# A change to a kernel

A Trainium2 kernel in raw Bass. Each change is traced through the code before it is run; then its result is given, and at the end why.

## The inputs

From the reference program:

~~~python
D_MODEL = 1024
BATCH = 1
SEQ = 256
DEPTH = 1
MIX_WIDTH = D_MODEL
PLE_DIM = 256
DA_WIDTH = MIX_WIDTH // 2
DA_HEADS = 4
DA_V_DIM = DA_WIDTH // DA_HEADS
DA_HEAD_DIM = DA_V_DIM // 2
ROT_DIM = DA_HEAD_DIM // 4
ROPE_THETA = 500000.0
Q_BLOCK = 128
HG_WIDTH = MIX_WIDTH - DA_WIDTH
HG_HEADS = 4
HG_KEY_DIM = HG_WIDTH // HG_HEADS
HG_VAL_DIM = HG_WIDTH // HG_HEADS
CHUNK = 64
D_FF = 2816
CONV_WIDTH = 3
EPS = 1e-6
IN_SPLIT_SIZES = (
    DA_HEADS * 2 * DA_HEAD_DIM,
    DA_HEADS * 2 * DA_HEAD_DIM,
    DA_HEADS * DA_V_DIM,
    HG_HEADS * HG_KEY_DIM,
    HG_HEADS * HG_KEY_DIM,
    HG_HEADS * HG_KEY_DIM,
    HG_HEADS * HG_VAL_DIM,
    HG_HEADS * HG_VAL_DIM,
)
IN_COLS = sum(IN_SPLIT_SIZES)
IN_SPLIT_POINTS = tuple(int(c) for c in np.cumsum(IN_SPLIT_SIZES)[:-1])
HEAD_DIM = 64
FOX_HEADS = 8
DSA_HEADS = 8
IDX_HEADS = 8
IDX_DIM = 32
TOPK_MAX = 256
ROPE_FRACTION = 4
N_SUBLAYERS = 3
NORM_EPS = 1e-6
FOX_WIDTH = FOX_HEADS * HEAD_DIM
def setup_inputs(seed=0):
    out = dict(first_inputs(seed))
    for name, value in second_inputs(seed + 1).items():
        if name != "x":
            out[name + "_2"] = value
    return out
def setup_inputs(seed=0):
    import zlib
    import numpy as np
    out = dict(_drawn_inputs(seed))
    spreads = {}
    factors = {'lam_q1': 8.0,
     'lam_k2': 2.871,
     'hg_lb_gamma': 3.599,
     'hg_norm_g': 2.838,
     'ffn_conv_b': 5.91,
     'norm_ple_g': 7.328,
     'ada_b_2': 3.561,
     'norm_g_2': 4.03,
     'fox_f_bias_2': 64.0,
     'fox_qk_g_2': 8.0,
     'dsa_qk_g_2': 8.0}
    for name, (base, spread) in spreads.items():
        noise = np.random.default_rng([zlib.crc32(name.encode()), seed]).standard_normal(out[name].shape)
        drawn = base * np.exp(spread * noise) if base else spread * noise
        out[name] = jnp.asarray(drawn.astype(out[name].dtype))
    for name, factor in factors.items():
        out[name] = (out[name] * factor).astype(out[name].dtype)
    return out
~~~

## The kernel

This version passes the check below. Parts that the changes do not touch are left out, as marked.

~~~python
from contextlib import ExitStack
import numpy as np
import concourse.bass as bass
from concourse import mybir
ALU = mybir.AluOpType
ACT = mybir.ActivationFunctionType
F32 = mybir.dt.float32
F32R = mybir.dt.float32r
I32 = mybir.dt.int32
AXX = mybir.AxisListType.X
P = 128
S = 256
TT = S // P
D = 1024
KT = D // P
FF = 2816
FSTEP = FF // 256
# ... lines 18 to 24 left out
THETA = 500000.0
IN1, OUT1, FFN1, PLE, PGATE = 0, 16, 20, 53, 54
FFN2, IN2, BRANCH, OUT2, FFN3, CHUNKS = 58, 91, 110, 114, 118, 151
# ... lines 28 to 52 left out
def constants():
# ... lines 54 to 59 left out
    for name, period, half in (("rotA", 64, 8), ("rotI", 32, 4)):
        for m in range(P):
            if m % period < half:
                part(name)[m + half, m] = -1.0
            elif m % period < 2 * half:
# ... lines 65 to 72 left out
    f_a = np.float32(THETA) ** (-np.arange(8, dtype=np.float32) / np.float32(8))
    f_i = np.float32(THETA) ** (-np.arange(0, 8, 2, dtype=np.float32) / np.float32(8))
    for m in range(P):
        if m % 64 < 16:
            part("freq")[m, 0] = f_a[m % 8]
# ... lines 78 to 80 left out
def two_blocks(nc, A, out):
    with ExitStack() as ctx:
# ... lines 83 to 87 left out
        def sem(name):
            if name not in sems:
                sems[name] = ctx.enter_context(nc.semaphore(name))
            return sems[name]
# ... lines 92 to 98 left out
        oh = sb("oh", [KT, S], F32R)
# ... lines 100 to 137 left out
        psW = psX[:, 0:3, :]
# ... lines 139 to 186 left out
        f_t, f_g, f_a = take(2, S), take(2, S), take(2, S)
# ... lines 188 to 213 left out
        def _(sp):
# ... lines 215 to 221 left out
            def rows2(b, w, r0):
                rows = slice(r0, r0 + 256) if isinstance(r0, int) else bass.ds(r0, 256)
                return [(kview(raw[b % 3], 2), w[rows, :].rearrange("(k p) n -> p k n", p=P))]
            def coldyn(b, w, c0):
                if isinstance(c0, int):
# ... lines 227 to 265 left out
                load(OUT1 + j, cols(OUT1 + j, A["w_out"][0], 256 * j))
            adaw = A["ada_w_2"][0].rearrange("(k p) n -> p k n", p=P)
            def ada_unit(u):
                if not (isinstance(u, int) and u == 0):
                    sp.wait_ge(sem("ada0_used"), u)
                c0 = 256 * u if isinstance(u, int) else bass.ds(256 * u, 256)
                src = adaw[:, :, 256 * u:256 * u + 256] if isinstance(u, int) else adaw[:, :, c0]
                sp.dma_start(kview(adar[0], KT), src).then_inc(sem("ada0_loaded"), 16)
            def ada_group(g, r):
                if r == 0:
                    sp.wait_ge(sem("ada0_used"), ADA_UNITS + g)
                elif not (isinstance(g, int) and g == 0):
                    sp.wait_ge(sem("ada1_used"), g)
                c0 = 256 * ADA_UNITS + 512 * g
                src = adaw[:, 4 * r:4 * r + 4, c0:c0 + 512] if isinstance(g, int) else adaw[:, 4 * r:4 * r + 4, bass.ds(c0, 512)]
                sp.dma_start(kview(adar[r], 4), src).then_inc(sem(f"ada{r}_loaded"), 16)
            def ffn(b, w1, w3, w2, ada):
                load(b, cols(b, w1, 0))
                load(b + 1, cols(b + 1, w3, 0))
                if ada:
                    ada(0, 0)
                def step(i):
                    for n, chunk in enumerate((coldyn(b + 2, w1, 256 * i + 256), coldyn(b + 3, w3, 256 * i + 256),
                                               rows2(b + 4, w2, 256 * i))):
                        load(b + 2 + n, chunk, i)
                        if ada:
                            ada(i, n + 1)
                if ada:
                    step(0)
                    step(1)
                with sp.Fori(2 if ada else 0, FSTEP - 2) as i:
                    step(i)
                step(FSTEP - 2)
                load(b + 32, rows2(b + 32, w2, 256 * (FSTEP - 1)))
            sp.wait_ge(sem("x_ready"), 3)
            def units(i, n):
                if n == 2 and not (isinstance(i, int) and i < 2):
                    ada_unit(i - 1)
            def groups(i, n):
                if isinstance(i, int) and i == 0:
                    if n < 3:
                        ada_unit(11 + n)
                    else:
                        ada_group(0, 0)
                elif n == 2 and not (isinstance(i, int) and i == 1):
                    ada_group(i - 1, 0)
                    ada_group(i - 1, 1)
            ada_unit(0)
            ffn(FFN1, A["w_ffn_gate"][0], A["w_ffn_up"][0], A["w_ffn_down"][0], units)
            load(PLE, [(kview(raw[PLE % 3], 2), A["w_ple"][0].rearrange("(k p) n -> p k n", p=P))])
            ada_unit(9)
            for j in range(4):
                load(PGATE + j, cols(PGATE + j, A["w_ple_gate"][0], 256 * j))
                if j == 2:
                    ada_unit(10)
            ada_group(0, 1)
            ffn(FFN2, *(A[f"ffn1_{w}_2"][0] for w in ("w1", "w3", "w2")), groups)
            for g in (9, 10):
                ada_group(g, 0)
                ada_group(g, 1)
            wi = A["w_in_2"][0]
            for j, (what, c0) in enumerate(IN2_COLS):
                n = IN2 + j
                if what == "misc":
                    load(n, [(kview(raw[n % 3], KT)[:, :, at:at + w], chunk_src(wi, c, w)) for at, c, w in MISC[c0]])
                else:
                    load(n, cols(n, wi, c0))
            for j in range(4):
                w = A["w_br_fox_2" if j % 2 == 0 else "w_br_dsa_2"][0]
                load(BRANCH + j, [(kview(raw[(BRANCH + j) % 3], 4), chunk_src(w, 512 * (j // 2), 512))])
            for j in range(4):
                load(OUT2 + j, cols(OUT2 + j, A["w_out_2"][0], 256 * j))
            ffn(FFN3, *(A[f"ffn2_{w}_2"][0] for w in ("w1", "w3", "w2")), None)
            o_v = out[0].rearrange("(t p) d -> p t d", p=P)
            for t in range(TT):
                sp.wait_ge(sem("out_ready"), t + 1)
                sp.dma_start(o_v[:, t, :], xtok[:, t, :]).then_inc(sem("stored"), 16)
            sp.wait_ge(sem("stored"), 32)
        def raw_count(b, i=0):
            extra = sum(len(MISC[m]) - 1 for m in range(2) if b >= IN2 + 6 + m and (b - IN2 - 6 - m) % 3 == 0)
            return 16 * (b // 3 + 1 + extra) + 16 * i
        @block.scalar
        def _(act):
            a_ = nc.scalar
            def hi(b, i=0):
                if isinstance(i, int) and b + 3 * i >= CHUNKS:
                    return
                act.wait_ge(sem(f"raw{b % 3}"), raw_count(b, i))
                if b >= RING:
                    act.wait_ge(sem("wt_used"), b - 2 + 3 * i)
                a_.copy(whi[b % 3][:, :], raw[b % 3][:, :]).then_inc(sem("hi_ready"), 1)
            def norm(m, need, p, shift):
                act.wait_ge(sem("x_ready"), need)
                for half in range(2):
                    v = slice(4 * half, 4 * half + 4)
                    a_.activation(nb[:, v, :], xT[:, v, :], ACT.Square).then_inc(sem("sq_ready"), 1)
                act.wait_ge(sem("mean_ready"), m + 1)
                a_.activation(rootv[:, :], psS[:, 0:S], ACT.Sqrt, bias=eps).then_inc(sem("root_ready"), 1)
                if p is None:
                    return
                for k in range(KT):
                    act.wait_ge(sem("hs_ready"), KT * p + k + 1)
                    a_.activation(hh[:, k, :], nb[:, k, :], ACT.Identity,
# ... lines 369 to 371 left out
            a_.copy(xT[:, 4:8, :], accv[:, 4:8, :]).then_inc(sem("x_copy"), 1)
            hi(0)
            hi(1)
            norm(0, 2, 0, lambda k: zero)
            act.wait_ge(sem("p_tr"), 1)
            a_.copy(pTh[:, :, :], psW[:, 2, :].rearrange("p (k s) -> p k s", k=2)).then_inc(sem("p_hi"), 1)
# ... lines 378 to 383 left out
            a_.activation(condT, colB("c", 0, 8), ACT.Silu).then_inc(sem("act_set"), 1)
# ... lines 385 to 388 left out
            for j, (what, c0) in enumerate(IN1_COLS):
                hi(IN1 + j + 2)
                bank = psW[:, j % 3, :]
                half = (j % 2) * 2
                two = bank.rearrange("p (a s) -> p a s", a=2)
                act.wait_ge(sem("wt_used"), IN1 + j + 1)
# ... lines 395 to 400 left out
                elif what == "g":
                    a_.activation(gT[:, half:half + 2, :], two, ACT.Sigmoid).then_inc(sem("gsig_ready"), 1)
                elif what == "hv":
                    a_.copy(hvt[:, :, (j % 2) * 256:(j % 2) * 256 + 256], two).then_inc(sem("in1_read_act"), 1)
                elif what in ("dq", "dk"):
                    a_.copy((qT if what == "dq" else kT)[:, half:half + 2, :], two).then_inc(sem("in1_read_act"), 1)
                elif what == "dv":
                    a_.copy(dvt[:, :, (j % 2) * 256:(j % 2) * 256 + 256], two).then_inc(sem("in1_read_act"), 1)
# ... lines 409 to 412 left out
                a_.activation(lf[:, d, :], lf[:, d, :], ACT.Ln, bias=lb[:, d:d + 1],
                              scale=omlb[:, d:d + 1]).then_inc(sem("lf_ready"), 1)
            for n in range(len(LEVELS) + 1):
                act.wait_ge(sem("lev_diff"), n + 1)
                a_.activation(qk[n % 2], qk[n % 2], ACT.Exp).then_inc(sem("lev_exp"), 1)
            def head_norm(tag, src, step, o_ready, per_half):
                for half in range(2):
                    act.wait_ge(sem(o_ready), per_half * (half + 1))
                    a_.activation(hn_sq[:, 2 * half:2 * half + 2, :], src(half), ACT.Square).then_inc(sem(f"{tag}_sq"), 1)
                for half in range(2):
                    act.wait_ge(sem(f"{tag}_mean"), half + 1)
                    a_.activation(hn_rt[:, 2 * half:2 * half + 2, :], psA[:, half, :].rearrange("p (a s) -> p a s", a=2),
                                  ACT.Sqrt, bias=eps).then_inc(sem(f"{tag}_root"), 1)
                for half in range(2):
                    act.wait_ge(sem(f"{tag}_of"), half + 1)
                    at = step + 2 * half
                    a_.copy(oh[:, at:at + 2, :], hn_of[:, 2 * half:2 * half + 2, :]).then_inc(sem(f"{tag}_ohi"), 1)
            head_norm("hg", lambda h: psW[:, h, :].rearrange("p (a s) -> p a s", a=2), 4, "hg_o", 1)
            for n in range(8):
                h, qt = n // 2, n % 2
                act.wait_ge(sem("da_max"), n + 1)
                if n >= 2:
                    act.wait_ge(sem("da_pt"), n - 1)
                for m in range(2):
                    a_.activation(da_p[n % 2][:, m, :], psX[:, 2 * (n % 2) + m, 0:256], ACT.Exp,
                                  bias=da_s[:, 16 + 2 * n + m:17 + 2 * n + m], scale=0.125,
                                  accum_out=da_s[:, 32 + 2 * n + m:33 + 2 * n + m]).then_inc(sem("da_exp"), 1)
                act.wait_ge(sem("da_pt"), n + 1)
                if h >= 2:
                    act.wait_ge(sem("da_oh"), h - 1)
                a_.copy(da_w[h % 2][:, :, P * qt:P * qt + P],
                        psA[:, n % 2, 0:256].rearrange("p (k q) -> p k q", k=2)).then_inc(sem("da_wt"), 1)
# ... lines 445 to 483 stand in the diff
                hi(PGATE + j + 2)
                act.wait_ge(sem("wt_used"), PGATE + j + 1)
                if j >= 2:
                    act.wait_ge(sem("x_ready"), 8 + j - 1)
                a_.activation(f_s[:, j % 2, :], psW[:, j % 3, :], ACT.Sigmoid).then_inc(sem("pg_sig"), 1)
# ... lines 489 to 495 stand in the diff
                if n:
                    act.wait_ge(sem("in2_read_dve"), n)
                a_.activation(m_rt[:, 0:width], psS[:, 0:width], ACT.Sqrt, bias=eps).then_inc(sem("m_root"), 1)
            for j, (what, c0) in enumerate(IN2_COLS):
                hi(IN2 + j + 2)
                if 1 <= j <= 7:
                    head_rms(j - 1, 256 if j == 7 else 512)
                act.wait_ge(sem("wt_used"), IN2 + j + 1)
                bank = psW[:, j % 3, :]
                two = bank.rearrange("p (a s) -> p a s", a=2)
                if what in ("fq", "fk", "dq") or (what, c0) == ("misc", 0):
                    w = 256 if what == "misc" else 512
                    if j >= 1:
                        act.wait_ge(sem("m_mean"), j)
                    a_.activation(m_sq[:, 0:w], bank[:, 0:w], ACT.Square).then_inc(sem("m_sq"), 1)
                    if what == "misc":
                        a_.copy(ikT, bank[:, 256:512]).then_inc(sem("misc_act"), 1)
                elif what == "misc":
                        a_.copy(iwt, psA[:, 1, 0:16].rearrange("p (t c) -> p t c", t=2)).then_inc(sem("misc_act"), 1)
                        a_.copy(dvt2, psA[:, 1, 128:256].rearrange("p (t c) -> p t c", t=2)).then_inc(sem("misc_act"), 1)
                elif what == "iq":
                    a_.copy(iqT, two).then_inc(sem("in2_read_act"), 1)
                elif what == "fv":
                    a_.copy(fvt[:, :, c0 - 1024:c0 - 768], two).then_inc(sem("in2_read_act"), 1)
                elif what in ("ga", "gb"):
                    k = 2 * ((j - 11) % 4)
                    a_.activation((gaS if what == "ga" else gbS)[:, k:k + 2, :], two, ACT.Sigmoid).then_inc(sem("in2_read_act"), 1)
            act.wait_ge(sem("ff_x"), 1)
            a_.activation(lgs[1][0:8, :], lgs[0][0:8, :], ACT.Abs).then_inc(sem("ff_act"), 1)
            act.wait_ge(sem("ff_act"), 1)
            a_.activation(lgs[1][0:8, :], lgs[1][0:8, :], ACT.Exp, scale=-1.0).then_inc(sem("ff_act"), 1)
            act.wait_ge(sem("ff_act"), 2)
            a_.activation(lgs[1][0:8, :], lgs[1][0:8, :], ACT.Ln, bias=one[0:8, :]).then_inc(sem("ff_act"), 1)
            def softmax_heads(tag, base):
                for h in range(8):
                    for qt in range(2):
                        act.wait_ge(sem(f"{tag}_max"), 2 * h + qt + 1)
                        if h >= 2:
                            act.wait_ge(sem(f"{tag}_pt"), h - 1)
                        v = m_p[h % 2][:, 0:128] if qt == 0 else m_p[h % 2][:, 128:384]
                        c = 2 * h + qt
                        a_.activation(v, v, ACT.Exp, bias=m_s[:, 32 + c:33 + c], scale=1.0,
                                      accum_out=m_s[:, 64 + c:65 + c]).then_inc(sem(f"{tag}_exp"), 1)
                    act.wait_ge(sem(f"{tag}_pt"), h + 1)
                    if h >= 2:
                        act.wait_ge(sem(f"{tag}_pv"), h - 1)
                    a_.copy(m_w[h % 2], psA[:, h % 2, 0:384]).then_inc(sem(f"{tag}_wt"), 1)
                for c in range(2):
                    act.wait_ge(sem(f"{tag}_pv"), 4 * c + 4)
                    dst = slice(4 * base + 2 * c, 4 * base + 2 * c + 2)
                    a_.copy(oh[:, dst, :], psA[:, 2 + c, :].rearrange("p (a s) -> p a s", a=2)).then_inc(sem(f"{tag}_ohi"), 1)
            softmax_heads("fox", 0)
            scale_i = 32 ** -0.5
            for qt in range(2):
                act.wait_ge(sem("ix_dots"), qt + 1)
                if qt == 1:
                    act.wait_ge(sem("ix_sum"), 1)
                w = 2 * P * (qt + 1)
                a_.activation(reluv[:, 0:4 * w].rearrange("p (a b) -> p a b", a=4), psA[:, :, 0:w], ACT.Relu,
                              scale=scale_i).then_inc(sem("ix_relu"), 1)
            softmax_heads("dsa", 1)
            for c in range(2):
                hi(BRANCH + 2 * c + 2)
                hi(BRANCH + 2 * c + 3)
                for t in range(2):
                    act.wait_ge(sem("mg_ready"), 2 * c + t + 1)
                    k = 4 * c + 2 * t
                    a_.copy(hh[:, k:k + 2, :], mg).then_inc(sem("mg_hi"), 1)
            for j in range(4):
# ... lines 565 to 571 stand in the diff
            a_.copy(xtok[:, 1, :], psA[:, 2:4, :].rearrange("p a b -> p (a b)")).then_inc(sem("out_ready"), 1)
        @block.vector
        def _(dve):
            v_ = nc.vector
            chain = [0, 0, 0]
            def link(ins):
                chain[0] += 1
                ins.then_inc(sem("dve_link"), 1)
                dve.wait_ge(sem("dve_link"), chain[0] + chain[1] * chain[2])
            def lo(b, i=0):
                if isinstance(i, int) and b + 3 * i >= CHUNKS:
                    return
                dve.wait_ge(sem("hi_ready"), b + 1 + 3 * i)
                v_.tensor_tensor(wlo[b % 3][:, :], raw[b % 3][:, :], whi[b % 3][:, :].bitcast(F32),
                                 ALU.subtract).then_inc(sem("lo_ready"), 1)
            def norm(m, p, gain, shift):
                dve.wait_ge(sem("root_ready"), m + 1)
                link(v_.reciprocal(rstd[:, :], rootv[:, :]))
                def low(k):
                    dve.wait_ge(sem("hhi_ready"), KT * p + k + 1)
                    v_.scalar_tensor_tensor(hl[:, k, :], nb[:, k, :], shift(k), hh[:, k, :].bitcast(F32),
                                            ALU.add, ALU.subtract).then_inc(sem("hlo_ready"), 1)
                for k in range(KT):
                    dst, s = (nb, "hs_ready") if p is not None else (xT, "x_ready")
                    v_.scalar_tensor_tensor(dst[:, k, :], xT[:, k, :], gain(k), rstd[:, :],
                                            ALU.mult, ALU.mult).then_inc(sem(s), 1)
                    if p is not None and k:
                        low(k - 1)
                if p is not None:
                    low(KT - 1)
            v_.memset(ones1k[:, :], 1.0 / D)
            v_.memset(ones128[:, :], 1.0 / P)
            v_.memset(ones[:, :], 1.0)
# ... lines 605 to 617 left out
            lo(0)
            lo(1)
# ... lines 620 to 623 left out
            v_.tensor_tensor(pTl[:, :, :], psW[:, 2, :].rearrange("p (k s) -> p k s", k=2), pTh[:, :, :].bitcast(F32),
# ... lines 625 to 661 left out
            for j, (what, c0) in enumerate(IN1_COLS):
                lo(IN1 + j + 2)
                half = (j % 2) * 2
                two = psW[:, j % 3, :].rearrange("p (a s) -> p a s", a=2)
# ... lines 666 to 668 left out
                elif what == "hq":
                    dve.wait_ge(sem("wt_used"), IN1 + j + 1)
# ... lines 671 to 688 left out
            def diffs(n):
# ... lines 690 to 700 left out
                B = LEVELS[n - 1]
# ... lines 702 to 706 left out
                nb_ = P // B
                for r in range(1):
                    mf = f0[:, :, :, H:H + 1].broadcast_to([P, 8, nb_, H])
                    mb = b0[:, :, :, H:H + 1].broadcast_to([P, 8, nb_, H])
# ... lines 711 to 714 left out
            def scaled(n):
# ... lines 716 to 722 left out
                B = LEVELS[n - 1]
# ... lines 724 to 764 left out
            def head_norm(tag, src, gain, step, silu):
# ... lines 766 to 774 left out
                for half in range(2):
                    dve.wait_ge(sem(f"{tag}_ohi"), half + 1)
                    at = step + 2 * half
                    v_.tensor_tensor(ol[:, at:at + 2, :], hn_of[:, 2 * half:2 * half + 2, :], oh[:, at:at + 2, :].bitcast(F32),
                                     ALU.subtract).then_inc(sem(f"{tag}_olo"), 1)
            head_norm("hg", lambda h: psW[:, h, :].rearrange("p (a s) -> p a s", a=2), colA("hgnorm"), 4, True)
# ... lines 781 to 788 left out
            for n in range(4):
# ... lines 790 to 793 left out
                rotary(x, x, psW[:, n % 3, :].rearrange("p (a s) -> p a s", a=2), 0, 2,
# ... lines 795 to 809 left out
            for j in range(4):
                lo(OUT1 + j + 2)
                dve.wait_ge(sem("wt_used"), OUT1 + j + 1)
                x = xT[:, 2 * j:2 * j + 2, :]
                v_.tensor_tensor(x, x, psW[:, j % 3, :].rearrange("p (a s) -> p a s", a=2), ALU.add).then_inc(sem("x_ready"), 1)
            gatep = psW[:, 0, :].rearrange("p (a s) -> p a s", a=2)
            upp = psW[:, 1, :].rearrange("p (a s) -> p a s", a=2)
            def conv(f, nb_, i, first):
                dve.wait_ge(sem("wt_used"), nb_ + 1 + 3 * i)
                if first:
                    dve.wait_ge(sem("ge_ready"), FSTEP * f + i + first)
                for t in range(2):
                    def tap(j):
                        if isinstance(i, int):
                            return colsA[:, 22 * j + 2 * (i + first) + t:22 * j + 2 * (i + first) + t + 1]
                        return colsA[:, bass.ds(2 * i + (22 * j + 2 * first + t), 1)]
                    ft = f_t[:, t, :]
# ... lines 827 to 829 left out
                ins.then_inc(sem("conv_ready"), 1)
            def ada_unit(u):
                dve.wait_ge(sem("ada0_loaded"), 16 * u + 16)
                if isinstance(u, int) and u == 0:
# ... lines 834 to 841 left out
                                                      ALU.mult, ALU.add)
                    if k < KT - 1:
                        link(ins)
                ins.then_inc(sem("ada0_used"), 1)
            def ada_part(g, r):
                if r == 0:
                    dve.wait_ge(sem("ada0_loaded"), 16 * (g + ADA_UNITS) + 16)
                    dve.wait_ge(sem("ada_sum"), g + ADA_UNITS + 1)
                else:
                    dve.wait_ge(sem("ada1_loaded"), 16 * g + 16)
                    dve.wait_ge(sem("ada0_used"), g + ADA_UNITS + 1)
                w = kview(adar[r], 4)
                for k in range(4):
                    c = condT[:, 4 * r + k:4 * r + k + 1]
                    if r == 0 and k == 0:
                        ins = v_.tensor_scalar(adacc[:, :], w[:, k, :], c, None, ALU.mult)
                    else:
                        ins = v_.scalar_tensor_tensor(adacc[:, :], w[:, k, :], c, adacc[:, :], ALU.mult, ALU.add)
                    if k < 3:
                        link(ins)
                ins.then_inc(sem(f"ada{r}_used"), 1)
            def modulation(pieces, c0, c1):
                dve.wait_ge(sem("ada_sum"), pieces + 1)
                link(v_.tensor_tensor(modT[:, c0:c1], psS[:, 256 + c0:256 + c1], colB("ada_b", c0, c1 - c0), ALU.add))
            def hidden(f, nb_, i, first):
                dve.wait_ge(sem("wt_used"), nb_ + 1 + 3 * i)
                dve.wait_ge(sem("ge_ready"), FSTEP * f + 1 + i + first)
                if f > 0 or first:
                    dve.wait_ge(sem("flo_ready"), FSTEP * f + i + first)
                v_.tensor_tensor(f_a, f_g, upp, ALU.mult).then_inc(sem("actf_ready"), 1)
            def hidden_lo(f, i, first):
                dve.wait_ge(sem("fhi_ready"), FSTEP * f + 1 + i + first)
# ... lines 874 to 891 stand in the diff
                if f == 0:
# ... lines 893 to 898 stand in the diff
                with dve.Fori(0, FSTEP - 2) as i:
                    chain[2] = i
                    step(f, b, i)
                assert chain[0] - start == links, (chain[0] - start, links)
                chain[0], chain[1], chain[2] = start + links * (FSTEP - 2), 0, 0
                step(f, b, FSTEP - 2)
                if f == 1:
# ... lines 906 to 912 stand in the diff
                        x = xT[:, 4 * c:4 * c + 4, :]
                        v_.tensor_tensor(x, x, accv[:, 4 * c:4 * c + 4, :], ALU.add).then_inc(sem("x_ready"), 1)
                else:
                    for k in range(KT):
                        v_.scalar_tensor_tensor(xT[:, k, :], accv[:, k, :], gate(k), xT[:, k, :], ALU.mult,
                                                ALU.add).then_inc(sem("x_ready"), 1)
            norm(1, 1, lambda k: colA("norm_ffn", k), lambda k: zero)
            ffn(FFN1, 0, None)
            norm(2, 2, lambda k: colA("norm_ple", k), lambda k: zero)
            lo(PLE + 2)
            for j in range(4):
                lo(PGATE + j + 2)
                dve.wait_ge(sem("pg_sig"), j + 1)
                dve.wait_ge(sem("wt_used"), PLE + 1)
                v = slice(2 * j, 2 * j + 2)
                sg = f_s[:, j % 2, :].rearrange("p (a s) -> p a s", a=2)
                link(v_.tensor_tensor(sg, sg, accv[:, v, :], ALU.mult))
                v_.tensor_tensor(xT[:, v, :], xT[:, v, :], sg, ALU.add).then_inc(sem("x_ready"), 1)
                ada_unit(10 + j)
            dve.wait_ge(sem("root_ready"), 4)
            modulation(ADA_UNITS, 0, 2 * ADA_UNITS)
            norm(3, None, lambda k: colA("final", k), None)
            def gains(s):
                v_.scalar_tensor_tensor(gain2[:, 8 * s:8 * s + 8], modT[:, 24 * s + 8:24 * s + 16], 1.0,
                                        colB("norm_g", 8 * s, 8), ALU.add, ALU.mult)
                gate = modT[:, 24 * s + 16:24 * s + 24]
                link(v_.tensor_scalar(gate, gate, 1.0 if s == 1 else 0.5, None, ALU.mult))
            gains(0)
            norm(4, 3, lambda k: gain2[:, k:k + 1], lambda k: modT[:, k:k + 1])
            ffn(FFN2, 1, lambda k: modT[:, 16 + k:17 + k])
            gains(1)
            gains(2)
            norm(5, 4, lambda k: gain2[:, 8 + k:9 + k], lambda k: modT[:, 24 + k:25 + k])
            def normed(n):
# ... lines 947 to 953 left out
                v_.scalar_tensor_tensor(dst, psW[:, n % 3, 0:w], gain, m_rt[:, 0:w], ALU.mult, ALU.mult).then_inc(sem("in2_read_dve"), 1)
            for j, (what, c0) in enumerate(IN2_COLS):
                lo(IN2 + j + 2)
                if 1 <= j <= 7:
                    normed(j - 1)
                if (what, c0) == ("misc", 1):
                    dve.wait_ge(sem("wt_used"), IN2 + j + 1)
# ... lines 961 to 977 left out
            def softmax_heads(tag, bias0, bias1):
                for h in range(8):
# ... lines 980 to 982 left out
                    bank = psW[:, h % 3, :]
# ... lines 984 to 994 left out
            def out_lo(tag, base):
                for c in range(2):
                    dve.wait_ge(sem(f"{tag}_ohi"), c + 1)
                    dst = slice(4 * base + 2 * c, 4 * base + 2 * c + 2)
                    v_.tensor_tensor(ol[:, dst, :], psA[:, 2 + c, :].rearrange("p (a s) -> p a s", a=2),
                                     oh[:, dst, :].bitcast(F32), ALU.subtract).then_inc(sem(f"{tag}_olo"), 1)
# ... lines 1001 to 1028 left out
            for c in range(2):
                lo(BRANCH + 2 * c + 2)
                lo(BRANCH + 2 * c + 3)
                dve.wait_ge(sem("wt_used"), BRANCH + 2 * c + 2)
# ... lines 1033 to 1046 left out
            for j in range(4):
                lo(OUT2 + j + 2)
                dve.wait_ge(sem("wt_used"), OUT2 + j + 1)
                for t in range(2):
                    k = 2 * j + t
                    v_.scalar_tensor_tensor(xT[:, k, :], psW[:, j % 3, 256 * t:256 * t + 256], modT[:, 40 + k:41 + k],
                                            xT[:, k, :], ALU.mult, ALU.add).then_inc(sem("x_ready"), 1)
            norm(6, 5, lambda k: gain2[:, 16 + k:17 + k], lambda k: modT[:, 48 + k:49 + k])
            ffn(FFN3, 2, lambda k: modT[:, 64 + k:65 + k])
        @block.tensor
        def _(pe):
# ... lines 1058 to 1069 left out
            def gemm(b, bank, xh, xl, i=0, first=None, done="wt_used"):
                have(b, i)
                for t in range(2):
                    for k in range(KT):
                        if first is not None and t == 0:
                            pe.wait_ge(sem("hlo_ready"), KT * first + k + 1)
# ... lines 1076 to 1078 left out
            def gemm_tok(b, bank):
# ... lines 1080 to 1084 left out
                ins.then_inc(sem("wt_used"), 1)
# ... lines 1086 to 1103 left out
            for k in range(2):
                for t in range(TT):
                    ins = pe.transpose(psW[:, 2, 256 * k + P * t:256 * k + P * t + P], ptok[:, t, P * k:P * k + P], ident)
            ins.then_inc(sem("p_tr"), 1)
            for j, (what, c0) in enumerate(IN1_COLS):
                if j == 2:
                    pe.wait_ge(sem("p_lo"), 1)
                if j >= 3:
# ... lines 1112 to 1114 left out
                    elif r < 8:
# ... lines 1116 to 1118 left out
                if what in ("hv", "dv"):
                    gemm_tok(IN1 + j, psW[:, j % 3, :])
                else:
                    gemm(IN1 + j, psW[:, j % 3, :], hh, hl, first=0 if j == 0 else None)
# ... lines 1123 to 1137 left out
            for h in range(4):
                for t in range(TT):
                    ins = pe.matmul(psW[:, h // 2, 256 * (h % 2):256 * (h % 2) + 256], hvt[:, t, P * h:P * h + P],
# ... lines 1141 to 1150 left out
            for n in range(4):
# ... lines 1152 to 1154 left out
                pe.matmul(psW[:, n % 3, :], rotA, x, start=True, stop=True).then_inc(sem("rot1"), 1)
# ... lines 1156 to 1182 left out
                        ins = pe.matmul(psA[:, 2 + h // 2, 256 * (h % 2):256 * (h % 2) + 256], dvt[:, kt, P * h:P * h + P],
                                        da_w[h % 2][:, kt, :], start=(kt == 0 and h % 2 == 0), stop=(kt == 1), skip_group_check=True)
                    ins.then_inc(sem("da_oh"), 1)
            head_means("da")
            pe.wait_ge(sem("hg_olo"), 2)
            pe.wait_ge(sem("da_olo"), 2)
            for j in range(4):
                if j == 3:
                    pe.wait_ge(sem("x_ready"), 3)
                gemm(OUT1 + j, psW[:, j % 3, :], oh, ol)
            def down(b, i, f, first):
                have(b, i)
                pe.wait_ge(sem("flo_ready"), FSTEP * f + i + first)
                for o in range(KT):
                    for k in range(2):
                        ins = mm3(accv[:, o, :], (b, 2), lambda w: w[:, k, P * o:P * o + P], oh[:, k, :], ol[:, k, :], False, False)
                ins.then_inc(sem("wt_used"), 1)
            def ada_sums(sem_used, u, n):
                pe.wait_ge(sem(sem_used), (u if sem_used == "ada0_used" else u - ADA_UNITS) + 1)
                c0 = 256 + (2 * u if n == 2 else 4 * u - 2 * ADA_UNITS)
                for k in range(n):
                    dst = psS[:, c0 + k:c0 + k + 1] if isinstance(u, int) else psS[:, bass.ds(c0 + k, 1)]
                    ins = pe.matmul(dst, adacc[:, P * k:P * k + P], ones[:, 0:1], start=True, stop=True,
                                    skip_group_check=True)
                ins.then_inc(sem("ada_sum"), 1)
            def ffn(b, f, norm_m, p, acc_free):
                mean(norm_m)
                pe.wait_ge(sem(acc_free[0]), acc_free[1])
                pe.wait_ge(sem("small_set"), 1)
                for a in range(4):
                    pe.matmul(psA[:, a, :], zeros[:, :], zeros[:, 0:1].broadcast_to([P, 512]), start=True, stop=False, skip_group_check=True)
                gemm(b, psW[:, 0, :], hh, hl, first=p)
                gemm(b + 1, psW[:, 1, :], hh, hl)
# ... lines 1216 to 1232 stand in the diff
            pe.wait_ge(sem("x_ready"), 8)
            have(PLE)
            for o in range(KT):
                for k in range(2):
                    ins = mm3(accv[:, o, :], (PLE, 2), lambda w: w[:, k, P * o:P * o + P], pTh[:, k, :], pTl[:, k, :],
                              o % 2 == 0 and k == 0, k == 1)
            ins.then_inc(sem("wt_used"), 1)
            mean(2)
            for j in range(4):
                if j == 3:
                    pe.wait_ge(sem("pg_sig"), 1)
                gemm(PGATE + j, psW[:, j % 3, :], hh, hl, first=2 if j == 0 else None)
                if j:
                    ada_sums("ada0_used", 9 + j, 2)
            ada_sums("ada0_used", 13, 2)
            mean(3)
            ffn(FFN2, 1, 4, 3, ("x_ready", 12))
            mean(5)
            def head_mean(n):
                w = 256 if IN2_COLS[n][0] == "misc" else 512
                pe.wait_ge(sem("m_sq"), n + 1)
                if n:
                    pe.wait_ge(sem("m_root"), n)
                pe.matmul(psS[:, 0:w], mean64, m_sq[:, 0:w], start=True, stop=True).then_inc(sem("m_mean"), 1)
            for j, (what, c0) in enumerate(IN2_COLS):
                b = IN2 + j
                bank = psW[:, j % 3, :]
                if j >= 3:
                    r = j - 3
                    if r <= 6:
                        pe.wait_ge(sem("in2_read_dve"), r + 1)
                        if r == 6:
                            pe.wait_ge(sem("misc_act"), 1)
                    elif r > 7:
# ... lines 1267 to 1269 left out
                elif (what, c0) == ("misc", 1):
# ... lines 1271 to 1280 left out
                    ins.then_inc(sem("wt_used"), 1)
                else:
                    gemm(b, bank, hh, hl, first=4 if j == 0 else None)
# ... lines 1284 to 1296 left out
            def softmax_heads(tag, score, v_of, prev):
                def sc(h):
                    if h >= 3:
                        pe.wait_ge(sem(f"{tag}_max"), 2 * (h - 3) + 2)
                    score(h, psW[:, h % 3, :]).then_inc(sem(f"{tag}_sc"), 1)
# ... lines 1302 to 1359 left out
            for j in range(4):
# ... lines 1361 to 1364 left out
                for o in range(4):
                    for k in range(4):
                        ins = mm3(psA[:, 2 * br + o // 2, 256 * (o % 2):256 * (o % 2) + 256], (b, 4),
                                  lambda w: w[:, k, P * o:P * o + P], oh[:, 4 * br + k, :], ol[:, 4 * br + k, :],
                                  k == 0 and o % 2 == 0, k == 3)
                ins.then_inc(sem("wt_used"), 1)
            pe.wait_ge(sem("mg_lo"), 4)
            for j in range(4):
                if j == 3:
                    pe.wait_ge(sem("x_ready"), 30)
                gemm(OUT2 + j, psW[:, j % 3, :], hh, hl)
            ffn(FFN3, 2, 6, 5, ("mg_lo", 4))
# ... lines 1377 to 1402 left out
~~~

## The check

Each version is built for the chip and then run in the instruction-level simulator with its race detector on. The run must end, and the outputs must be finite and agree with the reference within bounds. A version can fail by a data race, a semaphore race, a deadlock, NaN or inf, wrong values, a read of memory that it has not written, or a refusal by the build. The simulator fills memory that was never written with NaN and refuses most reads of bytes that still belong to an earlier tile.

## Change 1, to the kernel above

~~~diff
--- before.py
+++ after.py
@@ -445,39 +445,38 @@
             head_norm("da", lambda h: psA[:, 2 + h, :].rearrange("p (a s) -> p a s", a=2), 0, "da_oh", 2)
             for j in range(4):
                 hi(OUT1 + j + 2)
-            def ffn(b, f, glu):
-                def gate(nb_, i, first):
-                    hi(nb_ + 2, i)
-                    if glu:
-                        act.wait_ge(sem("conv_ready"), FSTEP * f + 1 + i + first)
+            def ffn(b, f):
+                def gate(i):
+                    if f == 0:
+                        act.wait_ge(sem("conv_ready"), i + 1)
                     else:
-                        act.wait_ge(sem("wt_used"), nb_ + 1 + 3 * i)
-                    if f > 0 or first:
-                        act.wait_ge(sem("actf_ready"), FSTEP * f + i + first)
-                    if glu:
-                        a_.activation(f_g, f_t, ACT.Gelu).then_inc(sem("ge_ready"), 1)
-                    else:
-                        a_.activation(f_g, psW[:, 0, :].rearrange("p (a s) -> p a s", a=2), ACT.Silu).then_inc(sem("ge_ready"), 1)
-                def down(nb_, i, first):
-                    hi(nb_ + 2, i)
-                    act.wait_ge(sem("actf_ready"), FSTEP * f + 1 + i + first)
-                    act.wait_ge(sem("wt_used"), nb_ + 1 + 3 * i)
+                        act.wait_ge(sem("wt_used"), b + 3 * i + (1 if isinstance(i, int) and i == 0 else 0))
+                    a_.activation(f_g, f_t if f == 0 else psW[:, 0, :].rearrange("p (a s) -> p a s", a=2),
+                                  ACT.Gelu if f == 0 else ACT.Silu).then_inc(sem("ge_ready"), 1)
+                def hidden_hi(i):
+                    act.wait_ge(sem("actf_ready"), FSTEP * f + i + 1)
                     a_.copy(oh[:, 0:2, :], f_a).then_inc(sem("fhi_ready"), 1)
-                gate(b, 0, 0)
+                def step(i):
+                    hi(b + 5, i)
+                    act.wait_ge(sem("actf_ready"), FSTEP * f + i + 1)
+                    gate(i + 1)
+                    hi(b + 6, i)
+                    hi(b + 7, i)
+                    act.wait_ge(sem("wt_used"), b + 5 + 3 * i)
+                    hidden_hi(i + 1)
+                hi(b + 2)
+                if f:
+                    act.wait_ge(sem("actf_ready"), FSTEP * f)
+                gate(0)
                 hi(b + 3)
-                act.wait_ge(sem("actf_ready"), FSTEP * f + 1)
-                a_.copy(oh[:, 0:2, :], f_a).then_inc(sem("fhi_ready"), 1)
+                hi(b + 4)
+                hidden_hi(0)
                 with act.Fori(0, FSTEP - 2) as i:
-                    gate(b + 2, i, 1)
-                    hi(b + 5, i)
-                    down(b + 4, i, 1)
-                gate(b + 29, 0, 10)
-                hi(b + 32)
-                down(b + 31, 0, 10)
-                hi(b + 34)
+                    step(i)
+                step(FSTEP - 2)
             norm(1, 6, 1, lambda k: zero)
             a_.preload_act_table(ACT.Gelu)
-            ffn(FFN1, 0, True)
+            ffn(FFN1, 0)
             norm(2, 8, 2, lambda k: zero)
             hi(PLE + 2)
             for j in range(4):
@@ -489,7 +488,7 @@
             norm(3, 12, None, None)
             norm(4, 20, 3, lambda k: modT[:, k:k + 1])
             a_.preload_act_table(ACT.Silu)
-            ffn(FFN2, 1, False)
+            ffn(FFN2, 1)
             norm(5, 28, 4, lambda k: modT[:, 24 + k:25 + k])
             def head_rms(n, width, post=None):
                 act.wait_ge(sem("m_mean"), n + 1)
@@ -565,7 +564,7 @@
                 hi(OUT2 + j + 2)
             norm(6, 36, 5, lambda k: modT[:, 48 + k:49 + k])
             a_.preload_act_table(ACT.Silu)
-            ffn(FFN3, 2, False)
+            ffn(FFN3, 2)
             act.wait_ge(sem("out_tr"), 1)
             a_.copy(xtok[:, 0, :], psA[:, 0:2, :].rearrange("p a b -> p (a b)")).then_inc(sem("out_ready"), 1)
             act.wait_ge(sem("out_tr"), 2)
@@ -874,18 +873,18 @@
                 dve.wait_ge(sem("actf_ready"), FSTEP * f + 1 + i + first)
                 v_.tensor_tensor(ol[:, 0:2, :], f_a, oh[:, 0:2, :].bitcast(F32), ALU.subtract).then_inc(sem("flo_ready"), 1)
             def step(f, b, i):
-                lo(b + 4, i)
                 if f == 0:
                     conv(f, b + 2, i, 1)
+                lo(b + 5, i)
                 if f == 1:
                     ada_part(i, 0)
-                lo(b + 5, i)
                 hidden(f, b + 3, i, 1)
+                lo(b + 6, i)
                 if f == 0:
                     ada_unit(i)
                 if f == 1:
                     ada_part(i, 1)
-                lo(b + 6, i)
+                lo(b + 7, i)
                 hidden_lo(f, i, 1)
             def ffn(b, f, gate):
                 lo(b + 2)
@@ -893,6 +892,7 @@
                     conv(f, b, 0, 0)
                 lo(b + 3)
                 hidden(f, b + 1, 0, 0)
+                lo(b + 4)
                 hidden_lo(f, 0, 0)
                 links, start = [11, 6, 0][f], chain[0]
                 chain[1] = links
@@ -906,7 +906,6 @@
                     ada_part(10, 0)
                     ada_part(10, 1)
                     modulation(ADA_UNITS + ADA_GROUPS, 2 * ADA_UNITS, 72)
-                lo(b + 34)
                 dve.wait_ge(sem("wt_used"), b + 33)
                 if gate is None:
                     for c in range(2):
@@ -1216,17 +1215,22 @@
                 def step(i):
                     pe.wait_ge(sem("ge_ready" if f else "conv_ready"), FSTEP * f + i + 1)
                     gemm(b + 2, psW[:, 0, :], hh, hl, i)
+                    if not (isinstance(i, int) and i == 0):
+                        ada(i - 1)
                     pe.wait_ge(sem("actf_ready"), FSTEP * f + i + 1)
                     gemm(b + 3, psW[:, 1, :], hh, hl, i)
                     down(b + 4, i, f, 1)
+                def ada(i):
                     if f == 0:
                         ada_sums("ada0_used", i, 2)
                     if f == 1:
                         ada_sums("ada1_used", i + ADA_UNITS, 4)
-                with pe.Fori(0, FSTEP - 2) as i:
+                step(0)
+                with pe.Fori(1, FSTEP - 2) as i:
                     step(i)
                 step(FSTEP - 2)
                 down(b + 32, 0, f, 11)
+                ada(FSTEP - 2)
                 if f == 1:
                     ada_sums("ada1_used", 10 + ADA_UNITS, 4)
             ffn(FFN1, 0, 1, 1, ("da_of", 2))
~~~

### Trace

1. Hunks in diff order.
 - ACT `ffn`: rewritten as `gate`, `hidden_hi`, `step`. It touches `f_g`, `oh[:, 0:2]`, `whi`, `hi_ready`, `ge_ready`, `fhi_ready`, and waits on `conv_ready`, `wt_used`, `actf_ready`. `hi(b+4)` moves ahead of the loop; the loop does `hi(b+5..b+7, i)`.
 - ACT calls: the `glu` argument is dropped at three places.
 - DVE `step`: `lo(b+5)`, `lo(b+6)`, `lo(b+7)` replace `lo(b+4)`, `lo(b+5)`, `lo(b+6)`. They now stand around `ada_part` and `ada_unit` in another order.
 - DVE `ffn`: `lo(b+4)` is added before the loop and `lo(b + 34)` removed after it.
 - PE `ffn`: `ada_sums` of step i moves to step i+1, after the gate gemm. `step(0)` is peeled and `ada(FSTEP - 2)` is added at the end (`psS` columns, `ada_sum`).

2. Are all chunks still converted once and in order? ACT does b+2, b+3, b+4, then the loop i=0..8 covers b+5..b+31, and `step(9)` does b+32, b+33, b+34. DVE does the same. FFN1 has b=20 and ends at 54, and `hi(PLE + 2)` continues at 55. FFN2 has b=58 and ends at 92, and IN2 continues at `IN2 + 2` = 93. FFN3 has b=118, so 151 and 152 are skipped by `b + 3 * i >= CHUNKS`. The counts agree.

3. Does each gate wait for its own gemm? Block 0 is chunk b, and `gate(0)` for f>0 waits `wt_used` b+1. In `step(i)`, `gate(i+1)` waits b+3(i+1) = b+3+3i, the count after gemm b+2+3i. For i=0 that is b+3, for i=4 b+15, for i=9 b+30, each correct. The overwrite of `f_g` follows `actf_ready` FSTEP*f+i+1, so `hidden` of block i has read it.

4. Can `hidden_hi(i+1)` overwrite `oh` while `down` i reads it? `act.wait_ge(sem("wt_used"), b + 5 + 3 * i)` names chunk b+4+3i, which is `down` i. It remains explicit where `hi(b+7, 9)` is skipped in FFN3. `ol` is written in `hidden_lo` after `fhi_ready`, which follows that wait. `hidden_hi(0)` comes after `hi(b+4)`, whose wait on `wt_used` b+2 lies past all earlier users of `oh`. That suspicion closes.

5. PE in FFN1: does the delayed `ada` starve DVE? `ada_sums` u runs in step u+1 between the gemms b+2 and b+3. DVE `ada_unit(i)` follows `hidden`, which waits `wt_used` b+4+3i, after the gemm b+3 that comes behind `ada(i-1)`. So the sum of unit i-1 has been issued by then. The exact wait inside `ada_unit` is left out. Coverage: Fori 1..8 gives units 0..7, `step(9)` gives 8, and the tail `ada(9)` gives 9. Each unit is summed once.

6. SP in FFN1: `units` issues `ada_unit(i-1)` after `load(b+3+3i)`. DVE `ada_unit(i)` therefore needs the load of b+6+3i first, and `lo(b+6,i)` standing before it asks for that same load. For i=9, b+33 is `PLE`: SP does `load(PLE, ...)` and then `ada_unit(9)`, whose wait `ada0_used` >= 9 is met by units 0..8. DVE does `lo(53)`, then `ada_unit(9)`, then `lo(54)`, and SP's `load(54)` follows `ada_unit(9)`. FFN1 moves through its tail.

7. FFN2 (f=1), first and middle trips. `ada_part(i,0)` waits `ada_sum` i+15, which needs group i-1, summed by PE in step i after gemm b+2. That gemm needs only `lo(b+5, i-1)` and `ge_ready` 11+i+1, so no cycle arises. In SP step i+1, `load(b+5+3i)` and `load(b+6+3i)` come first, then `ada_group(i,0)` and `ada_group(i,1)`. Their waits ask for `ada0_used` 14+i and `ada1_used` i, met by DVE step i-1. At i=4, `lo(b+6,4)` needs load b+18, and the newest SP group ahead of it is group 3, waiting on `ada1_used` >= 3. DVE has finished parts 0..3 by then, so the middle trip runs.

8. FFN2, last trip: is the SP order after step 9 the same as in the middle trips? It is not. SP code after the ffn call:
`for g in (9, 10): ada_group(g, 0); ada_group(g, 1)` comes before the IN2 loads. Within `ffn`, step 9 issues group 8, then `load(b + 32)` = chunk 90 follows. Then SP runs (9,0), (9,1), (10,0), (10,1), and only afterwards `load(91)`.
 The waits are: (9,0) `ada0_used` >= 23; (9,1) `ada1_used` >= 9; (10,0) `ada0_used` >= 24; (10,1) `ada1_used` >= 10.

9. DVE `step(9)` in the new order: `lo(b+5,9)` = `lo(90)`, whose load is already issued. `ada_part(9,0)` raises `ada0_used` to 14+10 = 24, releasing (10,0). `hidden` runs. Next is `lo(b + 6, i)` = `lo(91)`, which waits `dve.wait_ge(sem("hi_ready"), 92)`. Only after it stands `ada_part(i, 1)`, which would bring `ada1_used` from 9 to 10.

10. Can `hi_ready` reach 92? ACT `hi(b + 6, 9)` = `hi(91)` waits `raw1` >= `raw_count(91)` = 16*(30+1) = 496, with no extra since 91 < IN2+6. The chunks in `raw[1]` are 1, 4, ..., 88, 91. Without chunk 91, thirty full loads give 480, so the wait needs chunk 91's own load. SP cannot issue it: the sequencer is stopped at `sp.wait_ge(sem("ada1_used"), g)` with g=10 while the value is 9.

11. Is there another source for `ada1_used`? The printed increment is `ins.then_inc(sem(f"ada{r}_used"), 1)` in `ada_part` with r=1, and g=9 is its tenth run on the in-order DVE stream. The cycle is DVE `lo(91)` -> ACT `hi(91)` -> SP `load(91)` -> SP wait on `ada1_used` 10 -> DVE `ada_part(9,1)`, behind `lo(91)`. The removed order put `ada_part(i, 1)` before the `lo` of b+33, so the passing code had no such loop. Slot timing inside `load`, left out, cannot break it, since `load(91)` is never reached.

12. Remaining places. In FFN2's end, `ada_part(10,0)` waits `ada_sum` 25, which needs the tail `ada(9)` after `down(b+32)`; that needs only `flo_ready` 22 and `lo(90)`, so it would be sound if reached. FFN3 has no ada stream and its tail skips. `psS` writes by the tail `ada(9)` precede `mean(2)` on PE, with `norm(1)` long finished.

13. Weighing: the buffer reuse and counts close, and FFN1 passes its tail. FFN2's last step holds a cycle that depends on no timing: SP, ACT and DVE wait on each other at `ada1_used` 10, `raw1` 496 and `hi_ready` 92. The forecast is a deadlock in the second feed-forward block, with no earlier fault found.

Verdict before the run: it deadlocks (chance of passing: 4 in 100).

### Result

The version deadlocked.

~~~text
DeadlockException: Deadlock detected!
simulate(): machine quiescent with 41 timeline(s) still parked — deadlock:
  core 0 I-2234: parked on SemWait { wait: SyncWait { sync_type: semaphore, id: 119, ant_name: Some("hi_ready"), wait_mode: sem_ge_imm, wait_value: Some(92), wait_reg: None }, receive_overhead_ns: 7 }
  core 0 I-290: parked on SemWait { wait: SyncWait { sync_type: semaphore, id: 113, ant_name: Some("ada1_used"), wait_mode: sem_ge_imm, wait_value: Some(10), wait_reg: None }, receive_overhead_ns: 0 }
  core 0 I-5747: parked on SemWait { wait: SyncWait { sync_type: semaphore, id: 202, ant_name: Some("flo_ready"), wait_mode: sem_ge_imm, wait_value: Some(22), wait_reg: None }, receive_overhead_ns: 29 }
~~~

## Trying a fix

Trace steps 9 to 11 found it. `hi_ready` 92 is DVE's `lo(91)`; `ada1_used` 10 is SP before `load(91)`; `flo_ready` 22 is PE's `down(b + 32, 0, f, 11)`, a follower. The repair puts `ada_part(i, 1)` ahead of `lo(b + 6, i)`, as before.

~~~diff
--- before.py
+++ after.py
@@ -880,9 +880,9 @@
                     ada_part(i, 0)
                 hidden(f, b + 3, i, 1)
-                lo(b + 6, i)
                 if f == 0:
                     ada_unit(i)
                 if f == 1:
                     ada_part(i, 1)
+                lo(b + 6, i)
                 lo(b + 7, i)
                 hidden_lo(f, i, 1)
~~~

`ada_part(9, 1)` needs only group 9, which SP issues after `load(90)` once `ada1_used` is 9. It raises the count to 10, so SP reaches `load(91)`. FFN1's `ada_unit(9)` needs no `lo(53)`, and link counts stay the same. `hi(92)` waits for chunk 89, which needs `flo_ready` 21 only. The main risk is a hidden fault in FFN2's tail or FFN3, which the run never reached; their printed counts agree, so a pass is likely. Chance of passing: 88 in 100.

The patched version passed the check.

The pass confirms that `ada_part(9, 1)` comes free; the patched version was not run on a chip. It cures the fault and gives up the early `lo(b + 6, i)`, in FFN1 too, where a move under `f == 1` alone would likely do. "needs only group 9" is false: `dve.wait_ge(sem("ada0_used"), g + ADA_UNITS + 1)` stands too. "`flo_ready` 21 only" is false: `down` also calls `have(b, i)`.

## Why change 1 failed

The rule comes from the code: a load queued behind a release wait cannot serve an instruction that stands before that release. The passing kernel had the same SP loop, and its DVE order, `ada_part(i, 1)` before `lo(b + 6, i)`, protected it. A chip would stall too (not run): the Trainium skill's page on debugging hangs names unsatisfiable semaphore waits as a cause.

The trace in hindsight. The forecast was right, and steps 9 to 11 decided it.

Step 7: "which needs group i-1" is false at i=0, where no such group exists. `ada_part(0, 0)` waits `ada_sum` 15, while the printed unit sums 0 to 13 give 14. The further increment is not printed, but the failing run had passed this wait when it parked at chunk 91. Two loading claims also fail at i=0. SP issues `ada_unit(0)` before the `ffn(FFN1, ...)` call, so step 6's need for the load of b+6+3i is not there. In step 7, SP step 1 issues no group, since `groups` skips i == 1 and group 0 was issued earlier. Neither touches the last trip.

Step 12: "that needs only `flo_ready` 22 and `lo(90)`" fits `down` at most. The tail sum also waits `ada1_used` 10, which `ada_part(9, 1)` supplies. The patched version's pass bears out that the rest of the tail is sound.

Step 5 left the wait inside `ada_unit` open. Reaching `FFN2` shows that FFN1 did not hang there.

To carry over. When chunk conversions are moved earlier on a consumer engine, compare the new order with the loading queue's order at every trip, the block's last one and what follows it included. A load queued behind a buffer-release wait must not be needed before the instruction that gives that release.
